# A change to a kernel

A Trainium2 kernel in Tile. Each change is traced through the code before it is run; then its result is given, and at the end why.

## The inputs

From the reference program:

~~~python
D_MODEL = 1024
BATCH = 1
SEQ = 2048
DEPTH = 1
D_MIX = D_MODEL
A_HEAD_DIM = 64
A_HEADS = (D_MIX // 2) // A_HEAD_DIM
A_WIDTH = A_HEADS * A_HEAD_DIM
DILATED_PATTERNS = ((128, 1), (512, 4), (2048, 16))
BLOCK = 128
B_HEADS = 8
QK_NOPE_DIM = 64
QK_ROPE_DIM = 32
V_HEAD_DIM = (D_MIX - A_WIDTH) // B_HEADS
B_WIDTH = B_HEADS * V_HEAD_DIM
Q_LORA_RANK = 256
KV_LORA_RANK = 128
ROPE_THETA = 10000.0
REL_BUCKETS = 32
REL_MAX_DISTANCE = 2048
EPS = 1e-6
IN_SPLITS = (A_WIDTH, A_WIDTH, A_WIDTH, A_WIDTH,
             Q_LORA_RANK, KV_LORA_RANK, QK_ROPE_DIM, B_WIDTH)
IN_COLS = sum(IN_SPLITS)
kernel_name = "hybrid_dilated_swa_mla_gated"
_drawn_inputs = setup_inputs
def setup_inputs(seed: int = 0) -> dict:
    key = jax.random.key(seed)
    ks = jax.random.split(key, 18)
    f32 = jnp.float32
    def nrm(k, shape, scale):
        return jax.random.normal(k, shape, f32) * scale
    def gain(k, shape):
        return 1.0 + 0.05 * jax.random.normal(k, shape, f32)
    x = jax.random.normal(ks[0], (BATCH, SEQ, D_MODEL), f32)
    offsets = jax.random.randint(ks[1], (BATCH, 1), 0, 1024, dtype=jnp.int32)
    positions = (jnp.arange(SEQ, dtype=jnp.int32)[None, :] + offsets).astype(jnp.int32)
    return {
        "x": x,
        "positions": positions,
        "rel_bias": nrm(ks[2], (REL_BUCKETS, A_HEADS), 0.1),
        "norm_gain": gain(ks[3], (DEPTH, D_MODEL)),
        "w_in": nrm(ks[4], (DEPTH, D_MODEL, IN_COLS), D_MODEL ** -0.5),
        "a_q_gain": gain(ks[5], (DEPTH, A_HEAD_DIM)),
        "a_k_gain": gain(ks[6], (DEPTH, A_HEAD_DIM)),
        "q_c_gain": gain(ks[7], (DEPTH, Q_LORA_RANK)),
        "w_uq": nrm(ks[8], (DEPTH, Q_LORA_RANK, B_HEADS * (QK_NOPE_DIM + QK_ROPE_DIM)), Q_LORA_RANK ** -0.5),
        "kv_c_gain": gain(ks[9], (DEPTH, KV_LORA_RANK)),
        "w_ukv": nrm(ks[10], (DEPTH, KV_LORA_RANK, B_HEADS * (QK_NOPE_DIM + V_HEAD_DIM)), KV_LORA_RANK ** -0.5),
        "qn_gain": gain(ks[11], (DEPTH, QK_NOPE_DIM)),
        "qr_gain": gain(ks[12], (DEPTH, QK_ROPE_DIM)),
        "kn_gain": gain(ks[13], (DEPTH, QK_NOPE_DIM)),
        "kr_gain": gain(ks[14], (DEPTH, QK_ROPE_DIM)),
        "w_out": nrm(ks[15], (DEPTH, D_MIX, D_MODEL), D_MIX ** -0.5),
    }
def setup_inputs(seed=0):
    import zlib
    import numpy as np
    out = dict(_drawn_inputs(seed))
    spreads = {}
    factors = {'rel_bias': 8.0,
     'norm_gain': 8.0,
     'a_q_gain': 8.0,
     'a_k_gain': 8.0,
     'q_c_gain': 8.0,
     'kv_c_gain': 8.0,
     'qn_gain': 8.0,
     'qr_gain': 8.0,
     'kn_gain': 8.0,
     'kr_gain': 8.0}
    for name, (base, spread) in spreads.items():
        noise = np.random.default_rng([zlib.crc32(name.encode()), seed]).standard_normal(out[name].shape)
        drawn = base * np.exp(spread * noise) if base else spread * noise
        out[name] = __import__('jax').numpy.asarray(drawn.astype(out[name].dtype))
    for name, factor in factors.items():
        out[name] = (out[name] * factor).astype(out[name].dtype)
    return out
~~~

## The kernel

This version passes the check below. Parts that the changes do not touch are left out, as marked.

~~~python
from contextlib import ExitStack
import numpy as np
import concourse.bass as bass
import concourse.tile as tile
from concourse import mybir
from concourse._compat import with_exitstack
import concourse._compat as _compat
def _warn_once_fixed(msg, *args, **kwargs):
    kwargs.pop("level", None)
    pass
_compat.warn_once_per_call_stack = _warn_once_fixed
_compat.log.warn_once_per_call_stack = _warn_once_fixed
# ... lines 13 to 21 left out
OP = mybir.AluOpType
AX = mybir.AxisListType
S = 2048
# ... lines 25 to 57 left out
class Pipe:
    def __init__(self):
        self.live = []
    def add(self, stages):
# ... lines 62 to 65 left out
        self.live = [u for u in self.live if u]
# ... lines 67 to 82 left out
def hybrid_kernel(ctx: ExitStack, tc: tile.TileContext, x, positions, rel_bias, norm_gain, w_in,
# ... lines 84 to 96 left out
    dr = ctx.enter_context(tc.tile_pool(name="dram", bufs=1, space=DRAM))
# ... lines 98 to 110 left out
    rD = [dr.tile([16, 128], F32, name=f"rD{i}") for i in range(16)]
# ... lines 112 to 160 left out
    def h0(b):
# ... lines 162 to 164 left out
        dve.tensor_tensor(st[:, 1:2], st[:, 0:1], st[:, 2:3], op=OP.add)
        dve.tensor_scalar(st[:, 1:2], st[:, 1:2], 1.0 / D, EPS, op0=OP.mult, op1=OP.add)
# ... lines 167 to 198 left out
    def w_load(n):
# ... lines 200 to 204 left out
        s = slice(2 * u, 2 * u + 2)
# ... lines 206 to 261 left out
    def rope_tables():
# ... lines 263 to 275 left out
        for part in TWO_PI_PARTS:
            dve.scalar_tensor_tensor(ang, t1, -part, ang, op0=OP.mult, op1=OP.add)
        for cmp_op, lim, add in ((OP.is_gt, 3.1415927410125732, -6.283185307179586),
                                 (OP.is_lt, -3.1415927410125732, 6.283185307179586)):
            dve.tensor_scalar(t1, ang, lim, add, op0=cmp_op, op1=OP.mult)
# ... lines 281 to 287 left out
        dve.tensor_scalar(tabs["c"], t3, -2.0, 1.0, op0=OP.mult, op1=OP.add)
# ... lines 289 to 353 left out
    def unit_g0(key, b):
# ... lines 355 to 362 left out
        def s2():
            m = st["m"]
            v_lo(st["v"], b, 0)
            dve.tensor_scalar(m[:, 1:2], m[:, 0:1], 1.0 / 256, EPS, op0=OP.mult, op1=OP.add)
# ... lines 367 to 375 left out
    def unit_g1(key, b):
# ... lines 377 to 385 left out
        def s2():
# ... lines 387 to 389 left out
            dve.tensor_scalar(m[:, 2:4], m[:, 2:4], EPS, None, op0=OP.add)
            rstd_pow(m[:, 4:6], m[:, 2:4], 2)
        def s3():
# ... lines 393 to 401 left out
            pool.tensor_tensor(krr[:, b % 8, 16:32], raw[:, 192:208], raw[:, 176:192], op=OP.add)
# ... lines 403 to 412 left out
    def unit_qk(key, b, p0, isq):
# ... lines 414 to 419 left out
        def s2():
            m = st["m"] = P1.tile([128, 12], F32, name="qst", bufs=3)
            dve.tensor_reduce(m[:, 0:4], st["sq"], axis=AX.X, op=OP.add)
            dve.tensor_scalar(m[:, 4:8], m[:, 0:4], 1.0 / 64, EPS, op0=OP.mult, op1=OP.add)
# ... lines 424 to 426 left out
        def s4():
# ... lines 428 to 431 left out
            cols = slice(b * 128, (b + 1) * 128)
# ... lines 433 to 446 left out
    def unit_z(key, j, c, row):
# ... lines 448 to 453 left out
        def s1():
            t = PZ.tile([128, 512], F32, name="zst", bufs=ZST)
            act.activation(t, st["ps"], AF.Tanh, scale=0.5)
            dve.scalar_tensor_tensor(t, t, 1.0, st["ps"], op0=OP.add, op1=OP.mult)
            store(GD[row][:, c * 512:(c + 1) * 512], t)
        return [s0, s1]
    def post(b, kind):
# ... lines 461 to 464 left out
        def split_c():
            ks = slice(0, 2) if isq else slice(2, 3)
# ... lines 467 to 493 left out
        def norm2():
            sq = st["sq"]
            m = st["m"] = P1.tile([128, 48], F32, name="pst", bufs=2)
            dve.tensor_reduce(m[:, 0:8], sq[:, :, 0:64], axis=AX.X, op=OP.add)
            dve.tensor_scalar(m[:, 16:24], m[:, 0:8], 1.0 / 64, EPS, op0=OP.mult, op1=OP.add)
            rstd_pow(m[:, 32:40], m[:, 16:24], 8)
        def norm3():
            sq, m = st["sq"], st["m"]
            dve.tensor_reduce(m[:, 8:16], sq[:, :, 64:96], axis=AX.X, op=OP.add)
            dve.tensor_scalar(m[:, 24:32], m[:, 8:16], 1.0 / 32, EPS, op0=OP.mult, op1=OP.add)
# ... lines 504 to 515 left out
        def rope():
# ... lines 517 to 524 left out
            pool.tensor_tensor(o[:, :, 16:32], qr[:, 1, :, 0:16], qr[:, 0, :, 16:32], op=OP.add)
# ... lines 526 to 530 left out
        def turn():
            cols = slice(b * 128, (b + 1) * 128)
# ... lines 533 to 569 left out
    for gi, (half, nm) in enumerate(seq):
# ... lines 571 to 588 left out
        for i, unit in enumerate(units):
# ... lines 590 to 608 left out
            main.add(unit)
# ... lines 610 to 649 left out
            if credit >= 1 and todo_bg and todo_bg[0][2] <= clock[0]:
                credit -= 1
                kind, b, _ = todo_bg.pop(0)
                bg.add(post(b, kind))
# ... lines 654 to 660 left out
    while todo_bg:
        kind, b, _ = todo_bg.pop(0)
        bg.add(post(b, kind))
# ... lines 664 to 693 left out
    PAS = pool_of("pas", "left")
    psS = pool_of("pss", "left", PSUM)
    PA2 = psO = None
    HD = [dict() for _ in range(8)]
# ... lines 698 to 700 left out
    def a_loadq(h):
        HD[h]["Q"] = PAS.tile([128, S], F32R, name="Q", bufs=1)
        sp.dma_start(f32(HD[h]["Q"]), qT[h % 2, h // 2])
    def a_loadk(h, i):
        k = HD[h]["K", i] = PAS.tile([128, S], F32R, name="KH" if i == 0 else "KL", bufs=2)
        for u in range(2):
            sp.dma_start(f32(k[64 * u:64 * u + 64, :]), kT[i, h // 2, 64 * (h % 2):64 * (h % 2) + 64, :])
    def q_turn(h, r):
        H = HD[h]
# ... lines 710 to 716 left out
    def a_loadb(h):
        raw = PAS.tile([128, 512], F32, name="braw", tag="Q23", bufs=4)
        b = HD[h]["bias"] = (PA2 if h % 2 else PAS).tile([128, 640], F32, name="bias", bufs=1)
        sp.dma_start(raw, biasD[h][:, 0:512])
        sp.dma_start(b[:, 512:640], biasD[h][:, 512:640])
        HD[h]["braw"] = raw
    def a_turnb(h):
        raw, b = HD[h]["braw"], HD[h]["bias"]
# ... lines 725 to 728 left out
    def a_loadv(h, w):
        H = HD[h]
# ... lines 731 to 749 left out
    def s_tile(h, w, m, u):
        H = HD[h]
# ... lines 752 to 768 left out
    def s_red(h, w, m, u):
        H = HD[h]
        ps = H.pop(("ps", w, m, u))
        for i in range(2):
# ... lines 773 to 775 left out
            acc = H["m"][1][:, 4 * m + n:4 * m + n + 1] if w == 1 else H["m"][2][:, m, n:n + 1]
            src = ps[:, i, 0:128] if first else ps[:, i, :]
            dve.tensor_tensor_reduce(
                out=H["P", w, m][:, n, lo:256], in0=src,
                in1=H["bias"][:, (w - 1) * 256 + lo:w * 256], scale=-1.0, scalar=1e30,
                op0=OP.add, op1=OP.min, accum_out=acc)
    def s_tile3(h, m):
        H = HD[h]
# ... lines 784 to 793 left out
    def s_red3(h, m):
        H = HD[h]
        r, u = divmod(m, 2)
        ps = H.pop(("ps", m))
        for i in range(2):
            b = r + 8 * u + 4 * i
            dve.tensor_tensor_reduce(
                out=H["P", 3, m // 4][:, 4 * (r % 2) + 2 * u + i, :], in0=ps[:, i, 128 * i:128 * i + 128],
                in1=H["bias"][:, 512:640], scale=-1.0, scalar=1e30,
                op0=OP.add, op1=OP.min, accum_out=H["m"][3][:, b:b + 1])
# ... lines 804 to 812 left out
    def pick(dst, src, order, sel):
        t = PP.tile([128, 4, 4, 4], F32, name="pk", bufs=1)
        dve.tensor_tensor(t, src.rearrange("p (a b c) -> p a b c", a=4, b=4), sel, op=OP.mult)
        dve.tensor_reduce(dst, t.rearrange(order), axis=AX.X, op=OP.add)
    def mid(sel):
        return sel[:, None, :, None].to_broadcast([128, 4, 4, 4])
    def m_fwd0(h):
        H = HD[h]
        H["e"] = expand8(H["m"][1], pool), spread(
            H["m"][2].rearrange("p r n -> p n r")[:, :, None, :].to_broadcast([128, 4, 4, 4]), mid(R32), "E32", pool)
    def m_fwd1(h):
        H = HD[h]
# ... lines 825 to 828 left out
    def m_fwd2(h):
        H = HD[h]
# ... lines 831 to 833 left out
        for n in range(4):
            q = slice(32 * n, 32 * n + 32)
# ... lines 836 to 838 left out
    def m_back1(h):
        H = HD[h]
# ... lines 841 to 844 left out
    def m_back2(h):
        H = HD[h]
# ... lines 847 to 853 left out
    def a_exp(h, w, m, ns=range(4)):
        H = HD[h]
        if w == 3 and m // 2 in B3:
            if m % 2 == 0 and (h, m) not in exp_done:
                exp_done.add((h, m))
# ... lines 859 to 863 left out
                H["b3"] = lambda: dve.tensor_reduce(den, p, axis=AX.X, op=OP.add)
            return
        for n in ns:
            if (h, w, m, n) in exp_done:
                continue
            exp_done.add((h, w, m, n))
            if w == 1:
                i = 4 * m + n
                first = i == 0
                bias, acc = H["mb"][:, 0, i:i + 1], H["den"][1][:, i:i + 1]
            elif w == 2:
                first = n == 0
                bias, acc = H["mb"][:, 1, 4 * m + n:4 * m + n + 1], H["den"][2][:, m, n:n + 1]
            else:
                i = m + 4 * n
                first = False
                bias, acc = H["mc"][:, i:i + 1], H["den"][3][:, i:i + 1]
# ... lines 881 to 884 left out
            act.activation(p, p, AF.Exp, bias=bias, scale=-1.0, accum_out=acc)
    def a_trans(h, w, m, u):
        H = HD[h]
        tp = psS.tile([128, 4, 128], F32, name="T", bufs=3)
# ... lines 889 to 898 left out
                pe.transpose(tp[:, i, :], H["P", 3, m // 2][:, 4 * (m % 2) + i, :], ident)
            H["tp", w, m, u] = tp, 4
    def a_evac(h, w, m, u):
        H = HD[h]
        tp, k = H.pop(("tp", w, m, u))
        t = H["PT", w, m, u] = PA2.tile([128, 4, 128], F32, name="PT", bufs=NPA)
        if w < 3 and (u == 1 or (h, m) in LATE):
            dve.tensor_copy(t[:, :k], tp[:, :k])
        else:
            act.activation(t[:, :k], tp[:, :k], AF.Copy)
    def a_pv(h, w, m, u):
        H = HD[h]
        if w < 3 and u == 0:
            H["O", w, m] = psO.tile([128, 512], F32, name="O", bufs=2)
        o = H["O", min(w, 2), m]
        pt = H.pop(("PT", w, m, u))
        V = H["V", w]
        if w == 3:
            for n in range(4):
                half = slice(64 * (n % 2), 64 * (n % 2) + 64)
                pe.matmul(o[half].rearrange("p (b s a) -> p s b a", s=4, a=8)[:, n], V[:, m + 4 * n, :],
                          pt[:, n, :].rearrange("p (b a) -> p b a", a=8),
                          start=False, stop=n > 1, skip_group_check=True)
            return
        todo = [(0, 0, 2), (1, 2, 2)] if u == 0 else [(2, 0, 2), (3, 2, 1)]
        if u and w == 1 and m:
            todo.append((-1, 3, 1))
        for n, i, k in todo:
            kb = 4 * m + n if w == 1 else 4 * n + m
            half = slice(64 * (n % 2), 64 * (n % 2) + 64)
            q = max(n, 0)
            pe.matmul(o[half, 128 * q:128 * (q + k)], V[:, kb, :], pt[:, i:i + k, :], start=(u == 0),
                      stop=(w == 1 and u == 1), skip_group_check=True)
    def a_acc(h, w, m):
        H = HD[h]
        if w == 1 and m == 0:
            H["acc"] = PA2.tile([128, S], F32, name="acc", bufs=2)
        acc, o = H["acc"], H["O", min(w, 2), m]
        if w == 1:
            if m == 0:
                dve.memset(o[64:128, 0:128], 0.0)
            act.activation(acc[:, 512 * m:512 * m + 512], o, AF.Copy)
        elif w == 3:
            dve.memset(o[64:128, 0:128].rearrange("p (b s a) -> p b s a", s=4, a=8)[:, :, 0:4:2], 0.0)
            a = part(acc, 2, m, 0, 4)
            dve.tensor_tensor(a, o.rearrange("p (b s a) -> p b s a", s=4, a=8), a, op=OP.add)
    def a_den0(h):
        H = HD[h]
        H["e"] = expand8(H["den"][3], pool), spread(H["den"][2].rearrange("p r n -> p n r")[:, :, None, :].to_broadcast([128, 4, 4, 4]),
                            mid(R32b), "E32", pool)
    def a_den1(h):
        H = HD[h]
        e8, e2 = H["e"]
        c = H["c"] = psS.tile([128, 2, 256], F32, name="S", bufs=3)
        pe.matmul(c[:, 0, 0:16], e8, R8b, start=True, stop=False, skip_group_check=True)
        pe.matmul(c[:, 1, 0:64], L32b, e2, start=False, stop=True, skip_group_check=True)
    def a_den2(h):
        H = HD[h]
        c = H["c"]
        rd = H["rden"] = PA2.tile([128, 16], F32, name="rden", bufs=2)
        pick(rd.rearrange("p (n y) -> p n y", n=4), c[:, 1, 0:64], "p n y r -> p n y r",
             R32[:, None, None, :].to_broadcast([128, 4, 4, 4]))
        dve.tensor_tensor(rd, c[:, 0, 0:16], rd, op=OP.add)
        dve.tensor_tensor(rd, H["den"][1], rd, op=OP.add)
        dve.reciprocal(rd, rd)
    def a_shift(h):
        H = HD[h]
        H["bot"] = PA2.tile([64, S], F32, name="bot", bufs=1)
        sp.dma_start(H["bot"], H["acc"][64:128, :])
        H["g"] = PA2.tile([64, S], F32, name="gA_", bufs=1)
        sp.dma_start(H["g"], GD[h // 2][64 * (h % 2):64 * (h % 2) + 64, :])
    def a_rd0(h):
        tp = psS.tile([128, 4, 128], F32, name="T", bufs=3)
        pe.transpose(tp[0:16, 0, :], HD[h]["rden"], ident)
        rt = HD[h]["rt"] = PA2.tile([16, 128], F32, name="rtA", bufs=1)
        dve.tensor_copy(rt, tp[0:16, 0, :])
    def a_rd1(h, m):
        rb = HD[h]["rb", m] = PA2.tile([64, 512], F32, name="rbA", bufs=2)
        dst = rD[h][4 * m:4 * m + 4, :]
        act.dma_start(rb, bass.AP(tensor=dst.tensor, offset=dst.offset, ap=[[0, 64], [1, 512]]))
# ... lines 979 to 990 stand in the diff
        tiles = [(1, m, u) for m in range(4) for u in range(2)]
        for m in range(4):
            tiles += [(2, m, u) for u in range(2)]
            if m % 2 == 0:
                tiles += [(3, 2 * m + u, None) for u in range(4)]
        steps = []
        def do(f, f3, t):
            if t[0] == 3:
                f3(h, t[1])
            else:
                f(h, *t)
        for i in range(25):
            def f(i=i):
                if i in (4, 6, 12, 16):
                    q_turn(h, (4, 6, 12, 16).index(i))
                if i < 24:
                    do(s_tile, s_tile3, tiles[i])
                if i:
                    do(s_red, s_red3, tiles[i - 1])
            steps.append(f)
        if 0 < h < 7:
            steps.insert(18, lambda: a_loadq(h + 1))
            steps.insert(LDS, lambda: (a_loadb(h + 1), a_loadk(h + 1, 0), a_loadk(h + 1, 1)))
        for f in (m_fwd0, m_fwd1, m_fwd2, m_back1, m_back2):
            steps.append(lambda f=f: f(h))
            steps.append(idle)
        return steps
    def s_groups(h):
        tiles = [(1, m, u) for m in range(4) for u in range(2)]
        for m in range(4):
            tiles += [(2, m, u) for u in range(2)]
            if m % 2 == 0:
                tiles += [(3, 2 * m + u, None) for u in range(4)]
        out = []
        for g in range(8):
            def tile(i):
                if i in QT:
                    q_turn(h, QT.index(i))
                t = tiles[i]
                if t[0] == 3:
                    s_tile3(h, t[1])
                else:
                    s_tile(h, *t)
            def red(i):
                t = tiles[i]
                if t[0] == 3:
                    s_red3(h, t[1])
                else:
                    s_red(h, *t)
            def end(g=g):
                if g == 1 and h < 7:
                    a_turnb(h + 1)
                if g == 0 and h < 7:
                    a_loadb(h + 1)
                    a_loadk(h + 1, 0)
                    a_loadk(h + 1, 1)
                if g == 5 and h < 7:
                    a_loadq(h + 1)
                if g == 7:
                    m_fwd0(h)
            r = range(3 * g, 3 * g + 3)
            out.append(([lambda i=i: tile(i) for i in r], [lambda i=i: red(i) for i in r], end))
        return out
    UNITS = [((1, m, 0), (1, m, 1)) for m in range(4)] + [((2, m, 0), (2, m, 1), (3, m, 0)) for m in range(4)]
    def p_exps(h, i):
        out = []
        for w in ((1,) if i < 4 else (2, 3)):
            out += [lambda w=w, n=n: a_exp(h, w, i % 4, [n]) for n in range(4)]
        return out
    def p_pv(h, i):
        for t in UNITS[i]:
            a_pv(h, *t)
        m = i % 4
        a_acc(h, 1 if i < 4 else 3, m)
    def a_outt(h, m):
        H = HD[h]
        s = slice(512 * m, 512 * m + 512)
        o, g = H["bot"][:, s], H["g"][:, s]
        tp = psS.tile([128, 4, 128], F32, name="T", bufs=3)
        for d in range(4):
            pe.transpose(tp[:, d, :], H["rden"][:, 4 * m + d:4 * m + d + 1].to_broadcast([128, 128]), ident)
        dve.tensor_tensor(g, tp[0:64].rearrange("p a b -> p (a b)"), g, op=OP.mult)
        dve.tensor_tensor(o, H["acc"][0:64, s], o, op=OP.add)
# ... lines 1074 to 1088 stand in the diff
    a_loadk(0, 0)
    a_loadk(0, 1)
    v_turn(2)
    v_turn(3)
    weave(zsteps[:ZC], seq_s(0))
    a_loadq(1)
    a_loadk(1, 0)
    a_loadk(1, 1)
    weave(zsteps[ZC:], [lambda w=w, m=m, n=n: a_exp(0, w, m, [n]) for w in (1, 2) for m in range(4) for n in range(4)])
    ST["psz"].close()
    ST["pz"].close()
    PA2 = pool_of("pa2", "right")
    psO = pool_of("pso", "right", PSUM)
    a_loadb(1)
    a_turnb(1)
    a_loadv(0, 1)
    a_loadv(0, 2)
    a_loadv(0, 3)
    HB = [dict() for _ in range(8)]
    PB0 = PB2 = PO1 = PO2 = None
    WO, MX = {}, {}
    def o_raw(k):
        return (PO1 if k < 4 else PO2).tile([128, D], F32, name="oraw", bufs=1 if k < 4 else 2)
    def o_w(k):
        p = PO1 if k < 4 else PO2
        hi = p.tile([128, D], F32R, name=f"woh{k}")
        lo = p.tile([128, D], F32R, name=f"wol{k}")
        r = o_raw(k)
        sp.dma_start(r, w_out[:, k, :])
        act.activation(hi, r, AF.Copy)
        pool.tensor_sub(lo, r, f32(hi))
        WO[k] = hi, lo
    def o_mix(c, k):
        if c == 0 and k < 3:
            hi = PO1.tile([128, 512], F32R, name=f"mh{k}")
            lo = PO1.tile([128, 512], F32R, name=f"ml{k}")
        else:
            hi = PO2.tile([128, 512], F32R, name="mh", bufs=MXB)
            lo = PO2.tile([128, 512], F32R, name="ml", bufs=MXB)
        r = PO1.tile([128, 512], F32, name="mraw1") if c == 0 and k < 3 else PO2.tile([128, 512], F32, name="mraw", bufs=2)
        for e in range(2):
            sp.dma_start(r[64 * e:64 * e + 64, :], mixD[2 * k + e][:, 512 * c:512 * c + 512])
        dve.tensor_scalar(hi, r, 0.5, None, op0=OP.mult)
        dve.scalar_tensor_tensor(lo, r, 0.5, f32(hi), op0=OP.mult, op1=OP.subtract)
        MX[c, k] = hi, lo
    def o_mm(b, k):
        c, o = divmod(b, 4)
        if k == 0:
            XO[b] = PO2.tile([128, D], F32, name="xo", bufs=4)
            sp.dma_start(XO[b], xv[b])
            PSO[b] = [psX.tile([128, 512], F32, name="po", bufs=8) for _ in range(2)]
        lh, ll = (t[:, o * 128:(o + 1) * 128] for t in MX[c, k])
        for u in range(2):
            s = slice(512 * u, 512 * u + 512)
            mm3(PSO[b][u], lh, ll, WO[k][0][:, s], WO[k][1][:, s], k == 0, k == 7)
    def o_end(b):
        for u in range(2):
            s = slice(512 * u, 512 * u + 512)
            dve.tensor_tensor(XO[b][:, s], PSO[b][u], XO[b][:, s], op=OP.add)
            sp.dma_start(yv[b][:, :, s], XO[b][:, s])
    XO, PSO = {}, {}
    def b_raw(h, which, u):
        H = HB[h]
        r = PB0.tile([96, 512], F32, name="qkraw", bufs=3)
        c = slice(512 * u, 512 * u + 512)
        sp.dma_start(r[0:64], (kN if which == "k" else qN)[h, :, c])
        sp.dma_start(r[64:96], kR[:, c] if which == "k" else qR[h, :, c])
        H["raw", which, u] = r
    def b_split(h, which, u):
        H = HB[h]
        if u == 0:
            p = PB2 if h % 2 else PB0
            H[which, "h"] = p.tile([96, S], F32R, name=which + "Bh", bufs=1)
            H[which, "l"] = p.tile([96, S], F32R, name=which + "Bl", bufs=1)
        rv = H.pop(("raw", which, u))
        hi, lo = (H[which, t][:, 512 * u:512 * u + 512] for t in "hl")
        pool.tensor_scalar(hi, rv, 1.0, None, op0=OP.mult)
        pool.tensor_sub(lo, rv, f32(hi))
    def b_loadv(h):
        H = HB[h]
# ... lines 1169 to 1172 left out
        H = HB[h]
# ... lines 1174 to 1177 left out
    def b_s(h, c, d, pc):
        H = HB[h]
# ... lines 1180 to 1199 left out
        q = slice(128 * i, 128 * i + 128)
        k = slice(k0, k0 + nm)
# ... lines 1202 to 1206 left out
        dve.tensor_tensor_reduce(out=p_part(h, c, d, k0, n), in0=ps[:, :n], in1=in1,
                                 scale=-SCALE_B, scalar=ms[:, pc - 1:pc] if pc else 1e30, op0=OP.add, op1=OP.min,
                                 accum_out=ms[:, pc:pc + 1])
    def b_exp(h, c, d):
        H = HB[h]
# ... lines 1212 to 1220 left out
        H = HB[h]
        d0 = max(0, j - 4 * c)
        tp = psS.tile([128, 4, 128], F32, name="T", bufs=3)
# ... lines 1224 to 1235 left out
        H = HB[h]
# ... lines 1237 to 1243 left out
    def b_den0(h, c):
        H = HB[h]
        rd = H["rd"] = PX.tile([128, 4], F32, name="rdB", bufs=2)
        den = H["den", c]
        if c > 1:
            dve.tensor_tensor(rd, den[:, 0, :], den[:, 1, :], op=OP.add)
# ... lines 1250 to 1252 left out
    def b_den1(h, c):
        H = HB[h]
        rd = H["rd"]
        tp = H["tpd"] = psS.tile([128, 4, 128], F32, name="T", bufs=3)
        if (h, c) != (7, 3):
            pe.transpose(tp[0:4, 0, :], rd, ident)
            rt = PX.tile([4, 128], F32, name="rtB", bufs=1)
            dve.tensor_copy(rt, tp[0:4, 0, :])
            dst = rD[8 + h][4 * c:4 * c + 4, :]
            sp.dma_start(dst, rt)
# ... lines 1263 to 1267 left out
    def b_out(h, c):
        H = HB[h]
# ... lines 1270 to 1274 left out
        dve.tensor_tensor(ob, o[0:64], ob, op=OP.add)
# ... lines 1276 to 1339 left out
    with tc.manual_schedule(engines={E.PE, E.DVE, E.Activation, E.Pool, E.SP}):
        gn = 0
        for n, (h, i) in enumerate(units):
# ... lines 1343 to 1370 left out
            if "b3" in HD[h]:
                HD[h].pop("b3")()
# ... lines 1373 to 1385 left out
            if n + SLEAD == 55:
                ST["pas"].close()
                PX = pool_of("px", "left")
# ... lines 1389 to 1521 left out
~~~

## The check

Each version is built for the chip and then run in the instruction-level simulator with its race detector on. The run must end, and the outputs must be finite and agree with the reference within bounds. A version can fail by a data race, a semaphore race, a deadlock, NaN or inf, wrong values, a read of memory that it has not written, or a refusal by the build. The simulator fills memory that was never written with NaN and refuses most reads of bytes that still belong to an earlier tile. Tile gives a tile its slot at its first write; tiles of one tag take their slots in the order in which the code first writes them, while other ready work may be reordered; a deadlock over slots is found when the kernel is built.

## Change 1, to the kernel above

~~~diff
--- before.py
+++ after.py
@@ -979,12 +979,14 @@
     def a_gate(h, m):
         g = HD[h]["g"][:, 512 * m:512 * m + 512]
         dve.tensor_tensor(g, HD[h]["rb", m], g, op=OP.mult)
+    def a_sum(h, m):
+        s = slice(512 * m, 512 * m + 512)
+        o = HD[h]["bot"][:, s]
+        pool.tensor_tensor(o, HD[h]["acc"][0:64, s], o, op=OP.add)
     def a_out(h, m):
-        H = HD[h]
         s = slice(512 * m, 512 * m + 512)
-        o, g = H["bot"][:, s], H["g"][:, s]
-        (dve if h == 7 else pool).tensor_tensor(o, H["acc"][0:64, s], o, op=OP.add)
-        pool.tensor_tensor(o, o, g, op=OP.mult)
+        o = HD[h]["bot"][:, s]
+        pool.tensor_tensor(o, o, HD[h]["g"][:, s], op=OP.mult)
     def a_store(h):
         sp.dma_start(mixD[h], HD[h]["bot"])
     def seq_s(h):
@@ -1074,15 +1076,16 @@
         pool.tensor_tensor(o, o, g, op=OP.mult)
     def tail(h):
         if h > 5:
-            return {0: [lambda: a_den0(h)], 1: [lambda: a_den1(h), lambda: a_den2(h), lambda: a_shift(h)],
-                    3: [lambda: a_outt(h, 0)], 4: [lambda: a_outt(h, 1)], 5: [lambda: a_outt(h, 2)],
-                    6: [lambda: a_outt(h, 3)], 7: [lambda: a_store(h)]}
-        return {0: [lambda: a_den0(h)], 1: [lambda: a_den1(h), lambda: a_den2(h)], 2: [lambda: a_shift(h), lambda: a_rd0(h)],
-                3: [lambda: act.dma_start(rD[h], HD[h]["rt"])],
-                4: [lambda: a_rd1(h, 0), lambda: a_rd1(h, 1)], 5: [lambda: a_gate(h, 0), lambda: a_gate(h, 1)],
-                6: [lambda: a_out(h, 0), lambda: a_out(h, 1), lambda: a_rd1(h, 2), lambda: a_rd1(h, 3)],
-                7: [lambda: a_gate(h, 2), lambda: a_gate(h, 3)], 8: [lambda: a_out(h, 2), lambda: a_out(h, 3)],
-                9: [lambda: a_store(h)]}
+            return {0: [lambda: a_den0(h)], 1: [lambda: a_den1(h), lambda: a_den2(h)], 3: [lambda: a_shift(h)],
+                    5: [lambda: a_outt(h, 0)], 6: [lambda: a_outt(h, 1)],
+                    7: [lambda: a_outt(h, 2), lambda: a_outt(h, 3), lambda: a_store(h)]}
+        return {0: [lambda: a_den0(h)], 1: [lambda: a_den1(h), lambda: a_den2(h)], 2: [lambda: a_rd0(h)],
+                3: [lambda: act.dma_start(rD[h], HD[h]["rt"]), lambda: a_shift(h)],
+                5: [lambda: a_rd1(h, 0), lambda: a_rd1(h, 1), lambda: a_sum(h, 0), lambda: a_sum(h, 1)],
+                6: [lambda: a_gate(h, 0), lambda: a_gate(h, 1), lambda: a_sum(h, 2), lambda: a_sum(h, 3)],
+                7: [lambda: a_out(h, 0), lambda: a_out(h, 1), lambda: a_rd1(h, 2), lambda: a_rd1(h, 3)],
+                8: [lambda: a_gate(h, 2), lambda: a_gate(h, 3)], 9: [lambda: a_out(h, 2), lambda: a_out(h, 3)],
+                10: [lambda: a_store(h)]}
     a_loadb(0)
     a_turnb(0)
     a_loadq(0)
~~~

### Trace

1. The diff, in its order.
   - New `a_sum(h, m)`: a Pool add of `acc[0:64, s]` into `bot[:, s]`.
   - `a_out`: loses the add and its DVE choice for h == 7, and keeps the Pool multiply of `bot` by `g`.
   - `tail`, h > 5: `a_shift` goes from 1 to 3, the `a_outt` calls from 3, 4, 5, 6 to 5, 6, 7, 7, and `a_store` stays at 7.
   - `tail`, h <= 5: `a_shift` 2 to 3, first `a_rd1` pair 4 to 5, first gates 5 to 6, first outs 6 to 7, second `a_rd1` pair 6 to 7, second gates 7 to 8, second outs 8 to 9, store 9 to 10. The sums enter at 5 and 6.
   - Tags involved: `bot` (1 slot), `gA_` (1), `acc` (2), `rden` (2), `rtA` (1), `rbA` (2), and PSUM tag `T` (3). No shape or bufs count changes.

2. Is the new operand set legal? `a_sum` uses `acc[0:64, s]` and `bot[:, s]`, both `PA2` tiles in SBUF, F32, 64 partitions from partition 0, 512 columns. Pool touches no PSUM here. For m = 0, s = 0:512; for m = 3, s = 1536:2048, inside S = 2048. The old `a_out` already named the same bytes. Legal.

3. Does every `bot` element get its sum once, and before its product? For h <= 5: sums 0 and 1 at key 5, sums 2 and 3 at key 6, outs 0 and 1 at key 7, outs 2 and 3 at key 9. Each m occurs once in each list. The product reads `bot` after the sum and `g` after the gate: gate 0 and 1 at 6 before out at 7, gate 2 and 3 at 8 before out at 9. Result: (acc + bot) * (rb * g), the old algebra. Sum and product of one m are both Pool over the same 64 partitions, so each core reads its own share, and Tile records the dependency as well.

4. Who fills `bot` and `g` before the first read? `sp.dma_start(H["bot"], H["acc"][64:128, :])` and the `g` load stand in `a_shift`, at key 3. The first `a_sum` is at 5 and the first gate at 6. For h > 5 `a_outt(h, 0)` is at 5. `HD[h]["bot"]` exists by then, so there is no Python lookup failure and no unwritten read.

5. `rb` and `rt`: `a_rd0` at 2 writes `rtA`, the DMA to `rD[h]` is at 3, and the reads in `a_rd1` are at 5 and 7. Are write and read of DRAM ordered? The Trainium skill's "DMA: Bandwidth & Descriptors" says a dependent DMA needs the completion semaphore of the first, and queue placement does not give it. The AP uses `dst.tensor` and `dst.offset` of the tile `rD[h]`, covering 4m to 4m+3 as 512 contiguous floats; dependency tracking names that tensor. The change only moves the read later and each head owns its `rD[h]`.

6. `rbA` with 2 slots: m = 0, 1 first written at key 5, read at 6. m = 2, 3 first written at key 7, after both readers were emitted at 6, and read at 8. The next head's pair arrives at its key 5, which is key 13 of this one if heads are eight units apart. At most two are live. No wait cycle over `rbA`: for its slot the ACT-issued load waits for earlier DVE gates.

7. Key 10 is new. Is it executed, and does it cross the next head? The driver that consumes `tail` is among the left-out lines. The old dict already held 8 and 9, beyond eight units per head (`UNITS` has 8 entries), so the driver carries keys past a head's end; whether it caps at 9 is not printed. With spacing 8, key 10 of h is key 2 of h+1.

8. Single-slot `bot`: head h's store is at key 10, that is h+1's key 2; h+1's `a_shift` creates its tile at key 3. The reader precedes the new first write by one key. h = 0: store at 10, head 1's shift at 11. h = 5: store at 10, head 6's shift at 3, or 11. h = 6: store at 7, head 7's shift at 11. In each case the old user's instructions are emitted before the new tile, so SP's slot wait is on earlier work. The retimed shift at 3 is exactly what makes room for key 10.

9. Single-slot `gA_`: last read for h <= 5 is `a_out(h, 3)` at 9, next head's key 1; next load at key 3. For h = 6 the last read is `a_outt(6, 3)` at 7. No overlap, no backward wait.

10. `acc` with 2 slots: `acc` of h+2 takes the slot of h at `a_acc(h+2, 1, 0)`. Readers of `acc(h)` in `tail` are the shift DMA at 3 and sums up to key 6; formerly the final add was at key 8. The last reader comes earlier, easing the ACT write of h+2. Heads 6 and 7 have no successor two later. The shift moved one key later for h <= 5, still well before key 8.

11. `rden` with 2 slots: in heads 6 and 7 `a_outt` reads it as late as key 7. Head 7's `a_den2` at its key 1 is key 9 of head 6, and two slots cover it either way.

12. Does the pair `a_outt(h, 2)`, `a_outt(h, 3)` at key 7 jam tag `T`? Each writes a `T` bank by four transposes and has its DVE reader emitted within the same call. PE's second transpose group needs a free slot of three. The danger would be `a_trans` tiles held across this point, with their evacuation emitted after the second call on DVE. The order of trans and evac within a key is left out, so no cycle follows from the printed lines; with two held, the first `a_outt` bank also becomes free by its own DVE read.

13. Is the PSUM bank touched by two engines in `a_outt`? PE writes all four slices, then DVE reads `tp[0:64]`; the skill's PSUM page calls for ordering by bank, and same-tile tracking supplies it. `tp` is one 2 KiB bank. DVE has one PSUM input and one SBUF input. This is unchanged code.

14. The end of head 7: the last key is 7 before and after, so `PA2` closing and the `mixD` readers in `o_mix` see the final store at the same key. Within key 7 the list emits both `a_outt` calls before `a_store`, so the store reads finished products. Head 5's `mixD[5]` store moves one key later, still inside head 7's units, before head 7's own last store.

15. Weighing: the riskiest new access is `a_store` at key 10 against the next `bot` tile; the next head's `a_shift` at key 3, that is key 11, closes it. Remaining doubts are the unseen driver's handling of key 10 and held `T` banks at key 7. Neither gives a fault on the printed lines, so the version is expected to pass.

Verdict before the run: it passes the check (chance of passing: 83 in 100).

### Result

The version passed the check.

## Why change 1 passed

A near version deadlocked:

~~~text
DeadlockException: Deadlock detected!
Tile bot_12269 (needed by I-12270, InstDMACopy from kernel.py::967) is waiting for a slot of tag 'bot' (without tag= or offset=, a tile's tag is its name) of pool 'pa2' (bufs=1); all of that tag's slots are held by bot_11937.
Tile qkraw_12801 (needed by I-12802, InstDMACopy from kernel.py::1157) is waiting for a slot of tag 'qkraw' (without tag= or offset=, a tile's tag is its name) of pool 'pb0' (bufs=3); all of that tag's slots are held by qkraw_12221, qkraw_12226, qkraw_12798.
[cut]
~~~

From that version to this one:

~~~diff
--- before.py
+++ after.py
@@ -1077,7 +1077,7 @@
     def tail(h):
         if h > 5:
-            return {0: [lambda: a_den0(h)], 1: [lambda: a_den1(h), lambda: a_den2(h), lambda: a_shift(h)],
-                    3: [lambda: a_outt(h, 0)], 4: [lambda: a_outt(h, 1)], 5: [lambda: a_outt(h, 2)],
-                    6: [lambda: a_outt(h, 3)], 7: [lambda: a_store(h)]}
+            return {0: [lambda: a_den0(h)], 1: [lambda: a_den1(h), lambda: a_den2(h)], 3: [lambda: a_shift(h)],
+                    5: [lambda: a_outt(h, 0)], 6: [lambda: a_outt(h, 1)],
+                    7: [lambda: a_outt(h, 2), lambda: a_outt(h, 3), lambda: a_store(h)]}
         return {0: [lambda: a_den0(h)], 1: [lambda: a_den1(h), lambda: a_den2(h)], 2: [lambda: a_rd0(h)],
                 3: [lambda: act.dma_start(rD[h], HD[h]["rt"]), lambda: a_shift(h)],
~~~

`bot` has one slot: `H["bot"] = PA2.tile([64, S], F32, name="bot", bufs=1)`. Its last reader for a head up to 5 is `a_store`, moved by this change to key 10. With eight units per head, that is the next head's key 2. The new `bot` is first written by the DMA in `a_shift`, now at key 3 for every head, so the releasing store comes first on the manually scheduled SP queue.

The near version kept `a_shift` at key 1 for `h > 5`. Head 6's load then stood at head 5's key 9, before head 5's store at key 10. Load and store both go through `sp.dma_start`, so the load waited for a slot that only the store behind it could free. The message says this: `bot_12269`, needed by an `InstDMACopy`, waits while `bot_11937` holds the only slot. That these are heads 6 and 5 is likely, since the message names no head and only the `h > 5` branch differs. Head 7 would not have met it, because head 6 stores at key 7. The `qkraw` entry is likely a consequence.

The deciding rule, one slot freed only after its last reader, comes from the code and the message.

The trace in hindsight. The forecast was right. Step 8 decided it: store at key 10, next shift at key 11, for head 5 to 6 as well. Key 10 of head 5 is head 6's key 2, by the spacing of step 8. Steps 7 and 12 rested on left-out lines, the driver of `tail` and the emission of `a_trans` and `a_evac`; step 5 assumed that tracking covers the hand-built AP on `rD`. The pass settles these three for the build and the simulator only: key 10 raised no fault, tag `T` did not jam, and the `rD` read raised no race. Chip behaviour is not run.

To carry over. When a store that last reads a one-slot tile is moved later across a head boundary, compare its key with the next head's first write of that tag in every branch of the schedule, including the special last heads, above all when both are issued in order on one queue.
